# A change to a kernel

A Trainium2 kernel in raw Bass. Each change is traced through the code before it is run; then its result is given, and at the end why.

## The inputs

From the reference program:

~~~python
D_MODEL = 2048
BATCH = 1
SEQ = 512
DEPTH = 1
DEC_BATCH = 1
DEC_SEQ = 64
PAST_LEN = 512
CHUNK = 64
LEFT_CHUNKS = 8
ATT_WINDOW = LEFT_CHUNKS * CHUNK
BAND = ATT_WINDOW + CHUNK
D_ATT = D_MODEL // 2
D_SSM = D_MODEL - D_ATT
HEAD_DIM = 64
N_ATT_HEADS = D_ATT // HEAD_DIM
REL_CLIP = 2 * CHUNK
SSM_GROUP = 16
N_SSM_GROUPS = D_SSM // SSM_GROUP
SSM_STATE = 64
PEER_HEADS = 8
PEER_TOPK = 16
N_KEYS = 128
N_EXPERTS = N_KEYS * N_KEYS
PEER_DKEY = 256
PEER_DHALF = PEER_DKEY // 2
PEER_BLOCK = 128
DN_ALPHA = (2.0 * DEPTH) ** 0.25
DN_BETA = (8.0 * DEPTH) ** -0.25
LN_EPS = 1e-5
RMS_EPS = 1e-6
kernel_name = 'hybrid_stream_encoder_chunkattn_s5_peer_step'
~~~

The reference program's inputs, by name, type and shape:

~~~text
x_prompt: float32 [1, 512, 2048]
x_sample: float32 [1, 64, 2048]
cache_attn_k: float32 [1, 1, 512, 16, 64]
cache_attn_v: float32 [1, 1, 512, 16, 64]
state_ssm_re: float32 [1, 1, 64, 64]
state_ssm_im: float32 [1, 1, 64, 64]
w_in: float32 [1, 2048, 4096]
rel_bias: float32 [1, 16, 257]
norm_attn_g: float32 [1, 1024]
ssm_a_re: float32 [1, 64, 64]
ssm_a_im: float32 [1, 64, 64]
ssm_log_dt: float32 [1, 64]
ssm_b_re: float32 [1, 64, 64, 16]
ssm_b_im: float32 [1, 64, 64, 16]
ssm_c_re: float32 [1, 64, 16, 64]
ssm_c_im: float32 [1, 64, 16, 64]
ssm_d: float32 [1, 64, 16]
ssm_glu_w: float32 [1, 64, 16, 16]
ssm_glu_b: float32 [1, 64, 16]
norm_ssm_g: float32 [1, 1024]
w_out: float32 [1, 2048, 2048]
ln1_g: float32 [1, 2048]
ln1_b: float32 [1, 2048]
peer_wq: float32 [1, 2048, 2048]
peer_keys: float32 [1, 8, 2, 128, 128]
peer_u: float32 [1, 16384, 2048]
peer_v: float32 [1, 16384, 2048]
ln2_g: float32 [1, 2048]
ln2_b: float32 [1, 2048]
~~~

## The kernel

This version passes the check below. Parts that the changes do not touch are left out, as marked.

~~~python
import math
from contextlib import ExitStack
import numpy as np
import concourse.bass as bass
from concourse import mybir
F32 = mybir.dt.float32
U32 = mybir.dt.uint32
ALU = mybir.AluOpType
ACT = mybir.ActivationFunctionType
AX = mybir.AxisListType
P = 128
D = 2048
KT = D // P
TP, TS = 512, 64
T = TP + TS
# ... lines 16 to 24 left out
C = CP + CS
GP = GRP // 2
NW = SL + 1
SLOTS = CP + 1 + CS + 1
PH, TOPK, NKEY = 8, 16, 128
# ... lines 30 to 41 stand in the diff
LOWEST = -3.0e38
MAGIC = 12582912.0
C1 = 6.28125
# ... lines 45 to 47 left out
class Chain:
    def __init__(self, eng, sem):
        self.eng, self.sem, self.n = eng, sem, 0
# ... lines 51 to 54 left out
    def zero(self):
        if self.n:
            self.eng.sem_clear(self.sem)
        self.n = 0
def build(nc, a, o):
    ctx = ExitStack()
    with ctx:
        sem = lambda name: ctx.enter_context(nc.semaphore(name))
        arena = ctx.enter_context(nc.sbuf_tensor("arena", [P, 53120], F32))
        bank = [ctx.enter_context(nc.psum_tensor(f"bank{i}", [P, 512], F32)) for i in range(4)]
        acc = ctx.enter_context(nc.psum_tensor("acc", [P, 2048], F32))
        gtp = [acc[:, 1024 + 512 * j:1280 + 512 * j] for j in range(2)]
        def at(off, n, parts=P):
            return arena[0:parts, off:off + n]
        X, UV, G, Q, K, V, R = 0, 9216, 14336, 18944, 23552, 28160, 32768
        W, TB, Z = 37504, 41600, 45696
# ... lines 71 to 80 left out
        ident = at(Z, P)
# ... lines 82 to 85 left out
        eps_ln, eps_rms, halfpi = (at(Z + 432 + i, 1) for i in range(3))
# ... lines 87 to 102 left out
        slots = (E6, E6 + 768, W, W + 768)
# ... lines 104 to 119 left out
        yT = at(R, 8 * T).rearrange("p (m t) -> p m t", m=8)
        yTs = at(R, 8 * T).rearrange("p (m s c) -> p m s c", m=8, s=SL)
        sq = [at(G + 576 * j, T) for j in range(2)]
        gt = [at(G + 1152 + 576 * j, T) for j in range(2)]
# ... lines 124 to 162 stand in the diff
        tscr = nc.dram_tensor("toeplitz_scratch", [GP, P, 2, P], F32).ap()
# ... lines 164 to 169 stand in the diff
        slab_done = sem("slab_done")
        slab_out = sem("slab_out")
        u_stored, u_moved = sem("u_stored"), sem("u_moved")
# ... lines 173 to 190 left out
        outs = sem("outputs_stored")
# ... lines 192 to 200 left out
            sem(n) for n in ("sq_ready", "sq_used", "ms_done", "rt_done", "cat_ready"))
        ln_in, xt_in, xin_free, mt_done, res_ready, var_ready, sd_ready, nb_ready, xh_ready, x1_ready, x1t_done, x1t_out = (
# ... lines 203 to 220 stand in the diff
            def slabs(first, count, src=None):
                src = first if src is None else src
                with sp.Fori(0, count // 2) as i:
                    for j in range(2):
                        sp.wait_ge(slab_done, first + 2 * i + j + 1)
                        sp.dma_start(wring[j].rearrange("p k c -> p (k c)"),
                                     a["w"][bass.ds(src + 2 * i + j, 1)].rearrange("a p n -> (a p) n")
                                     ).then_inc(w_in[j], 16)
            sp.dma_start(xT, a["x_t"].rearrange("(k p) t -> p k t", p=P)).then_inc(x_in, 16)
# ... lines 230 to 254 left out
            with sp.Fori(0, NPAIR // 2) as i:
                for b in range(2):
# ... lines 257 to 261 left out
                    sp.dma_start(Mb[b], mscr[bass.ds(2 * m, 2)].rearrange("h p c -> p h c")).then_inc(a_in[b], 16)
            slabs(32, 16)
            sp.wait_ge(cat_ready, 2)
            sp.dma_start(lng, a["ln1_g"].partition_broadcast(P)).then_inc(ln_in, 16)
            sp.dma_start(lnb, a["ln1_b"].partition_broadcast(P)).then_inc(ln_in, 16)
            def tokens(t):
                t0, n = TILES[t]
                for r0 in range(0, P, n):
                    sp.dma_start(xin[r0:r0 + n], a["x_tok"][t0:t0 + n, :]).then_inc(xt_in, 16)
            tokens(0)
# ... lines 272 to 296 stand in the diff
            pool.dma_start(kext.rearrange("(g a) h n -> (a h) g n", a=8)[:, :, 0:7 * SG],
                           zer.rearrange("p (g n) -> p g n", g=8)).then_inc(zeros_stored, 16)
# ... lines 299 to 302 left out
            pool.sem_inc(bias_done, 1)
# ... lines 304 to 306 left out
            def ca_round(i):
                for b in range(2):
# ... lines 309 to 314 left out
                    for r, (w1, c1, w2, c2) in enumerate(((Wr, Cr, NWi, Ci), (NWi, Cr, Wr, Ci))):
                        link(nc.gpsimd.tensor_tensor(tP[0], wv(w1), cvv(c1), ALU.mult))
                        link(nc.gpsimd.tensor_tensor(tP[1], wv(w2), cvv(c2), ALU.mult))
                        for g2 in range(2):
                            s = slice(64 * g2, 64 * g2 + 64)
                            dst = CAz[b][s, r, g2, :].rearrange("p (k h) -> p k h", k=NW)
# ... lines 321 to 341 left out
            with pool.Fori(0, NPAIR // 2) as i:
                for b in range(2):
# ... lines 344 to 348 left out
                    pool.sem_inc(qz_ready, 1)
                    pool.wait_ge(vt_done, m + 1)
                    link(nc.gpsimd.tensor_copy(vs, qkv[:, bass.ds(16 * T + m * T, T)]))
                    pool.sem_inc(vs_ready, 1)
                link.zero()
# ... lines 354 to 408 stand in the diff
            act.sem_inc(slab_out, 2)
            act.sem_inc(pt_out, 2)
            act.sem_inc(gt_ready, 1)
            act.sem_inc(k_out, 1)
            act.sem_inc(s_out, 1)
            act.sem_inc(y_out, 4)
            act.sem_inc(vt_out, 1)
            act.sem_inc(o_out, 1)
# ... lines 417 to 513 left out
            with act.Fori(0, NPAIR // 2) as i:
                for b in range(2):
# ... lines 516 to 528 left out
                    for u in range(NU):
# ... lines 530 to 533 left out
                        src = acc[:, 512 * (u % 2):512 * (u % 2) + 512]
# ... lines 535 to 549 left out
            for m in range(8):
# ... lines 551 to 554 left out
                nc.scalar.activation(gt[m % 2][:, TP:T], bank[2 + m % 2][:, 0:TS], ACT.Sigmoid,
                                     bias=glub[:, m:m + 1]).then_inc(sig_done, 1)
            act.wait_ge(o_out, NPAIR + 1)
            for n in range(16):
                src = attT[:, n, :] if n < 8 else yT[:, n - 8, :]
# ... lines 560 to 564 left out
            for n in range(2):
                act.wait_ge(ms_done, n + 1)
                nc.scalar.activation(rs[n][:, 0:TP], bank[n][:, :], ACT.Sqrt, bias=eps_rms, scale=1.0 / 1024)
                nc.scalar.activation(rs[n][:, TP:T], bank[2 + n][:, 0:TS], ACT.Sqrt, bias=eps_rms,
                                     scale=1.0 / 1024).then_inc(rt_done, 1)
            act.wait_ge(kv_out, 32)
            def mixed(first, group):
                c0, width = GROUPS[group]
                with act.Fori(0, 8) as i:
                    for b in range(2):
                        act.wait_ge(slab_done, first + 2 * i + b + 3)
                        nc.scalar.copy(at(K, KT * T)[:, bass.ds((2 * i + b) * T + c0, width)],
                                       bank[b][:, 0:width]).then_inc(slab_out, 1)
            def ln1(t):
                n = TILES[t][1]
                t0 = TILES[t][0]
                act.wait_ge(var_ready, t + 1)
                nc.scalar.activation(lnr[:, 0:1], bna[:, 1:2], ACT.Sqrt, bias=eps_ln).then_inc(sd_ready, 1)
                act.wait_ge(nb_ready, t + 1)
                nc.scalar.activation(xhat, xhat, ACT.Identity, bias=lnr[:, 1:2], scale=lnr[:, 0:1]).then_inc(xh_ready, 1)
                for c in range(4):
# ... lines 586 to 611 stand in the diff
            scores(0)
            mixed(64, 1)
            gates(0)
# ... lines 615 to 647 stand in the diff
            tt, ts_, stt = nc.vector.tensor_tensor, nc.vector.tensor_scalar, nc.vector.scalar_tensor_tensor
            dve.sem_inc(sc_used, 2)
# ... lines 650 to 807 left out
            def norm(xv, var, sd, nb, xh, ready, t):
                for c in range(4):
                    ins = nc.vector.bn_stats(bns[:, c, :], xv[:, 512 * c:512 * c + 512])
                link(ins)
                nc.vector.bn_aggr(bna, bns.rearrange("p a b -> p (a b)")).then_inc(var, 1)
                dve.wait_ge(sd, t + 1)
                link(nc.vector.reciprocal(lnr[:, 0:1], lnr[:, 0:1]))
                stt(lnr[:, 1:2], bna[:, 0:1], -1.0, lnr[:, 0:1], ALU.mult, ALU.mult).then_inc(nb, 1)
                dve.wait_ge(xh, t + 1)
            dve.wait_ge(ln_in, 32)
            def ln1(t):
# ... lines 819 to 822 left out
                ins.then_inc(res_ready, 1)
                dve.wait_ge(res_ready, t + 1)
# ... lines 825 to 856 stand in the diff
                link(nc.vector.tensor_copy(pos2, pu))
                full = [P, PH, TOPK, TOPK]
                eq = onehot(t)
                e4 = eq.rearrange("p (h k j) -> p h k j", h=PH, k=TOPK)
                for c in range(2):
# ... lines 862 to 878 stand in the diff
                link(tt(wts[:, t * KK:(t + 1) * KK].rearrange("p (h k) -> p h k", h=PH), rv,
                        hs8.unsqueeze(2).to_broadcast([P, PH, TOPK]), ALU.mult))
# ... lines 881 to 967 stand in the diff
            def carrier():
                mm(bank[2][:, 400:402], ident, ident[:, 0:2], start=True, stop=True)
            pe.sem_inc(slab_done, 2)
            pe.sem_inc(k_done, 2)
            pe.sem_inc(s_done, 2)
            pe.sem_inc(pair_done, 2)
            pe.sem_inc(vt_done, 1)
            pe.sem_inc(pt_done, 2)
            pe.sem_inc(o_done, 2)
# ... lines 977 to 1125 left out
            def ln1(t):
                t0, n = TILES[t]
# ... lines 1128 to 1134 left out
                pe.wait_ge(x1_ready, t + 1)
                for c in range(4):
                    if 4 * t + c >= 2:
# ... lines 1138 to 1144 stand in the diff
                if t:
                    pe.wait_ge(score_out, t)
                for c in range(4):
                    for q in range(4):
                        for r0 in range(0, P, n):
                            ins = mm(bank[c][r0:r0 + n, P * q:P * q + P], qpT[:, 4 * c + q, t0:t0 + n],
                                     keysT[:, 4 * c + q, :], start=True, stop=True)
                    ins.then_inc(score_done, 1)
            mixed(32, 0)
            pe.wait_ge(slab_out, 50)
            ln1(0)
# ... lines 1156 to 1162 stand in the diff
            pe.wait_ge(slab_out, 82)
            for t in range(1, NT):
                ln1(t)
# ... lines 1166 to 1199 stand in the diff
    tok = np.concatenate([f["x_prompt"][0], f["x_sample"][0]], axis=0)
    slab = lambda w: w.reshape(KT, P, -1, P).transpose(2, 1, 0, 3).reshape(-1, P, D)
    w_in = slab(f["w_in"][0])
# ... lines 1203 to 1205 left out
    return {
# ... lines 1207 to 1214 left out
        "ident": np.eye(P, dtype=np.float32), "ident2": np.tile(np.eye(TS, dtype=np.float32), (2, 2)),
# ... lines 1216 to 1220 left out
        "ck": f["cache_attn_k"][0, 0].reshape(TP, NPAIR, P).transpose(1, 2, 0),
        "cv": f["cache_attn_v"][0, 0].reshape(4, P, NPAIR, P).transpose(2, 1, 0, 3).reshape(NPAIR, P, TP),
# ... lines 1223 to 1228 stand in the diff
    from concourse.bass_utils import run_bass_kernel_spmd
    nc = bacc.Bacc("TRN2", target_bir_lowering=False, num_devices=1)
# ... lines 1231 to 1239 left out
    got = run_bass_kernel_spmd(nc, [arrays], core_ids=[0]).results[0]
# ... lines 1241 to 1247 left out
~~~

## The check

Each version is built for the chip and then run in the instruction-level simulator with its race detector on. The run must end, and the outputs must be finite and agree with the reference within bounds. A version can fail by a data race, a semaphore race, a deadlock, NaN or inf, wrong values, a read of memory that it has not written, or a refusal by the build. The simulator fills memory that was never written with NaN and refuses most reads of bytes that still belong to an earlier tile.

## Change 1, to the kernel above

~~~diff
--- before.py
+++ after.py
@@ -30,12 +30,16 @@
 KK = PH * TOPK
 TILES = [(0, P), (P, P), (2 * P, P), (3 * P, P), (4 * P, TS)]
 NT = len(TILES)
+GROUPS = [(0, P), (P, T - P)]
 STEPS = [KK, KK, KK, KK, KK // 2]
-GROUPS = [(0, P), (P, T - P)]
-FIRST = 28
-DURING = 2 * (NT - 1)
-LEAD = 24
-RING = 4
+NG = 2
+S0 = NG * P
+NSD = T - S0
+EB = 128
+UR, VR = 4, 4
+EC = 16
+EAHEAD = 32
+LN2_AT = {1: 0, 3: 1, 9: 2, 17: 3}
 ALPHA = 2.0 ** 0.25
 LN_EPS, RMS_EPS = 1e-5, 1e-6
 NEG = -1e30
@@ -124,39 +128,46 @@
         rs = [at(G + 2304 + 576 * j, T) for j in range(2)]
         attT = at(Q, 8 * T).rearrange("p (m t) -> p m t", m=8)
         mixT = at(K, KT * T).rearrange("p (m t) -> p m t", m=KT)
-        x1 = at(X, NT * D).rearrange("p (t d) -> p t d", t=NT)
         xin = at(X + 10240, D)
         xhat = at(X + 12288, D)
         lng, lnb = at(G, D), at(G + 2048, D)
         qpT = mixT
-        scored = lambda t: at(Q if t else X + 10240, D)
-        onehot = lambda t: at(R if t else X + 12288, D)
-        ur = [at(b, D) for b in (TB, TB + 2048, X + 10240, X + 12288)]
-        vr = [at(b, D) for b in (W, W + 2048, Q + 2048, R + 2048)]
+        x1s = [at(X, D), at(X + 2048, D), at(X + 8192, D), at(X + 8192, D), at(X + 8192, D)]
+        x1f = [at(X, D), at(X + 2048, D), at(Q, D), at(Q + 2048, D), at(R, D)]
+        accB = at(X + 8192, D)
+        x1T = lambda k: (attT if k < 8 else yT)[:, k % 8, :]
+        scored = lambda t: at(G if t else X + 10240, D)
+        onehot = lambda t: at(G + 2048 if t else X + 12288, D)
+        sstage = lambda t: at(X + 10240 + 2048 * (t % 2), D)
+        ur = [at(b, D) for b in (X + 4096, X + 6144, TB, TB + 2048)]
+        vr = [at(K + 2048 * j, D) for j in range(VR)] + ur
+        ud = [at(b, D).rearrange("p (k e) -> p k e", k=KT) for b in (W, W + 2048, X + 10240, X + 12288)]
+        astg = [at(K + 8192 + NSD * j, NSD) for j in range(2)]
         F0 = Z + 448
         keysT = at(F0, 2048).rearrange("p (m n) -> p m n", m=16)
+        idxe = at(F0 + 512, NSD).bitcast(U32)
         dots, wts = (at(F0 + 2048 + 640 * i, 640) for i in range(2))
         idx = at(F0 + 3328, 640).bitcast(U32)
         F1 = F0 + 3968
-        sh, sh2 = at(F1, 256), at(F1 + 256, 256)
+        sh2 = at(F1, 256)
         hv = at(F1 + 512, 32)
         hi = at(F1 + 544, 32).bitcast(U32)
-        cv = at(F1 + 576, 16)
-        ci = at(F1 + 592, 16).bitcast(U32)
         i12 = at(F1 + 608, 256).rearrange("p (c h k) -> p c h k", c=2, h=PH)
         topv = at(F1 + 864, 128).rearrange("p (h k) -> p h k", h=PH)
         topp = at(F1 + 992, 128).bitcast(U32)
         pos2 = at(F1 + 1120, 256)
         row = [at(F1 + 1376 + 128 * i, 128) for i in range(2)]
         hs8 = at(F1 + 1632, 8)
-        stage = [at(F1 + 1640 + j, 1).bitcast(U32) for j in range(2 * RING)]
         bns = at(F1 + 1648, 24).rearrange("p (a b) -> p a b", a=4)
         bna = at(F1 + 1672, 2)
         lnr = at(F1 + 1674, 2)
         ident2 = at(F1 + 1704, P)
         cand, cand2 = (at(F1 + 1832 + 256 * i, 256) for i in range(2))
-        diag = [at(F1 + 2344 + P * j, P) for j in range(4)]
-        assert F1 + 2344 + 4 * P <= 53120
+        gl = at(F1 + 2344, 128)
+        rowg = [at(F1 + 2472, 128)] + [at(F0 + 128 * i, 128) for i in range(4)]
+        tokoff = at(F1 + 2600, 3)
+        assert F1 + 2603 <= 53120
+        bk = bank + [acc[:, 512 * j:512 * j + 512] for j in range(4)]
         uscr = nc.dram_tensor("u_scratch", [1024, SL, C], F32).ap()
         yscr = nc.dram_tensor("y_scratch", [1024, SL, C], F32).ap()
         kext = nc.dram_tensor("kernel_scratch", [GRP, SG, 15 * SG], F32).ap()
@@ -164,6 +175,9 @@
         cscr = nc.dram_tensor("c_scratch", [GP, P, 2, 2, P], F32).ap()
         escr = nc.dram_tensor("distance_scratch", [H, EXT], F32).ap()
         mscr = nc.dram_tensor("bias_scratch", [H, P, BW], F32).ap()
+        x1scr = nc.dram_tensor("x1_scratch", [NT - NG, P, D], F32).ap()
+        sscr = nc.dram_tensor("score_scratch", [NT - NG, P, D], F32).ap()
+        ascr = nc.dram_tensor("expert_scratch", [EB * P * NSD, 1], F32).ap()
         ssm_in, consts_in = sem("ssm_in"), sem("consts_in")
         x_in = sem("x_in")
         w_in = [sem(f"w_in{j}") for j in range(2)]
@@ -203,18 +217,33 @@
             sem(n) for n in ("ln_in", "xt_in", "xin_free", "mt_done", "res_ready", "var_ready", "sd_ready",
                              "nb_ready", "xh_ready", "x1_ready", "x1t_done", "x1t_out"))
         keys_in, ln2_in = sem("keys_in"), sem("ln2_in")
-        score_done, score_out, score_used = sem("score_done"), sem("score_out"), sem("score_used")
+        score_done, score_out = sem("score_done"), sem("score_out")
+        sc_stored, sc_in = sem("scores_stored"), sem("scores_in")
         gx, ge = sem("gate_logits"), sem("gate_exp")
         idx_ready = sem("idx_ready")
-        u_got = [sem(f"u_got{j}") for j in range(RING)]
-        v_got = [sem(f"v_got{j}") for j in range(RING)]
+        u_got = [sem(f"u_got{j}") for j in range(UR)]
+        v_got = [sem(f"v_got{j}") for j in range(VR + UR)]
+        e_got = [sem(f"e_got{j}") for j in range(4)]
         u_used, v_used = sem("u_used"), sem("v_used")
         dots_ready, act_ready, wts_ready = sem("dots_ready"), sem("act_ready"), sem("wts_ready")
-        diag_ready = sem("diag_ready")
-        ffn_done, ffn_read = sem("ffn_done"), sem("ffn_read")
+        x1_stored, x1_in, x1_scaled = sem("x1_stored"), sem("x1_in"), sem("x1_scaled")
+        ud_in = [sem(f"ud_in{j}") for j in range(4)]
+        ud_used, a_out = sem("ud_used"), sem("a_out")
+        a_st = [sem(f"a_stored{j}") for j in range(2)]
+        fin4, comb = sem("last_tile_summed"), sem("halves_combined")
         var2, sd2, nb2, xh2, y_ready = sem("var2"), sem("sd2"), sem("nb2"), sem("xh2"), sem("y_ready")
         dve_chain, act_chain, pool_chain = sem("dve_chain"), sem("act_chain"), sem("pool_chain")
         NU = 10
+        def vplace(v):
+            t = min(v // KK, NT - 1)
+            return t, v - t * KK
+        def vslot(v):
+            return v % VR if v < NG * KK else v % (VR + UR)
+        def vturn(v):
+            same = [w for w in range(v + 1) if vslot(w) == vslot(v)]
+            return len(same), same[-2] if len(same) > 1 else None
+        NV = sum(STEPS)
+        NE = sum(STEPS[NG:])
         block = ctx.enter_context(nc.Block())
         @block.sync
         def _(sp):
@@ -272,25 +301,51 @@
             slabs(48, 16)
             sp.dma_start(keysT.rearrange("p m n -> p (m n)"), a["keys_t"]).then_inc(keys_in, 16)
             sp.dma_start(ident2, a["ident2"]).then_inc(keys_in, 16)
-            slabs(64, 16, src=32)
-            sp.wait_ge(u_used, FIRST + RING)
-            for t in range(1, NT):
+            sp.dma_start(tokoff, a["tok_off"]).then_inc(keys_in, 16)
+            slabs(64, 8, src=32)
+            sp.wait_ge(idx_ready, 1)
+            tokens(1)
+            slabs(72, 8, src=40)
+            for t in range(2, NT):
                 sp.wait_ge(xin_free, t)
                 tokens(t)
             slabs(80, 16, src=48)
-            sp.wait_ge(x1_ready, NT)
+            def experts_in(b, j):
+                sp.dma_start(ud[b].rearrange("p k e -> p (k e)"),
+                             a["ut"][bass.ds(j, 1)].rearrange("a p n -> (a p) n")).then_inc(ud_in[b], 16)
+            def products_out(b, j):
+                sp.wait_ge(a_out, 8 + j + 1)
+                sp.dma_start(ascr.rearrange("(j p t) o -> j p (t o)", p=P, t=NSD)[bass.ds(j, 1)].rearrange(
+                    "a p t -> (a p) t"), astg[b % 2]).then_inc(a_st[b % 2], 16)
+            for b in range(4):
+                if b < 2:
+                    sp.wait_ge(slab_done, 98)
+                else:
+                    sp.wait_ge(sc_stored, 16 * (NT - NG))
+                experts_in(b, b)
+            with sp.Fori(1, EB // 4) as i:
+                for b in range(4):
+                    sp.wait_ge(ud_used, 4 * i + b - 3)
+                    experts_in(b, 4 * i + b)
+                    products_out(b, 4 * i + b - 4)
+            for b in range(4):
+                products_out(b, EB - 4 + b)
+            sp.wait_ge(ud_used, EB)
+            sp.wait_ge(x1_stored, 16 * (NT - NG))
+            for t in range(NG, NT):
+                n = TILES[t][1]
+                sp.dma_start(x1f[t][0:n], x1scr[t - NG, 0:n, :]).then_inc(x1_in, 16)
+            sp.wait_ge(idx_ready, NT)
             sp.dma_start(lng, a["ln2_g"].partition_broadcast(P)).then_inc(ln2_in, 16)
             sp.dma_start(lnb, a["ln2_b"].partition_broadcast(P)).then_inc(ln2_in, 16)
             for t, (t0, n) in enumerate(TILES):
                 sp.wait_ge(y_ready, t + 1)
-                sp.dma_start(o["y"][t0:t0 + n, :], x1[0:n, t, :]).then_inc(outs, 16)
+                sp.dma_start(o["y"][t0:t0 + n, :], x1f[t][0:n]).then_inc(outs, 16)
             sp.wait_ge(outs, 16 * (NT + 1))
             sp.wait_ge(kv_out, 32)
         @block.gpsimd
         def _(pool):
             link = Chain(pool, pool_chain)
-            pool.sem_inc(u_used, RING)
-            pool.sem_inc(v_used, RING)
             pool.wait_ge(ext_done, 1)
             pool.dma_start(escr, ext).then_inc(ext_stored, 16)
             pool.wait_ge(zero_done, 1)
@@ -354,55 +409,65 @@
             pool.wait_ge(y_stored, 16 * SL)
             pool.dma_start(yT, yscr.rearrange("(m p) s c -> p m (s c)", p=P)).then_inc(y_moved, 16)
             link.zero()
-            table = {0: a["peer_u"], 1: a["peer_v"]}
-            def fetch(kind, t, step, slot):
-                ring, got = ((ur, u_got), (vr, v_got))[kind]
-                s = stage[RING * kind + slot]
-                link(nc.gpsimd.tensor_copy(s, idx[:, bass.ds(t * KK + step, 1)]))
+            def u_row(s):
+                if s >= UR:
+                    pool.wait_ge(u_used, s - UR + 1)
                 pool.indirect_dma_start(
-                    out=ring[slot], out_offset=None, in_=table[kind],
-                    in_offset=bass.IndirectOffsetOnAxis(ap=s, axis=0)).then_inc(got[slot], 16)
-            def rows_of(tu, u0, nu, tv, v0, nv):
-                turns = max(nu, nv) // 8
-                with pool.Fori(0, turns) as i:
-                    for j in range(8):
-                        for kind, t, s0, per in ((0, tu, u0, nu // turns), (1, tv, v0, nv // turns)):
-                            if per == 0 or j * per % 8:
-                                continue
-                            jj = j * per // 8
-                            pool.wait_ge((u_used, v_used)[kind], t * KK + s0 + per * i + jj + 1)
-                            fetch(kind, t, s0 + per * i + jj, jj % RING)
-                    link.zero()
+                    out=ur[s % UR], out_offset=None, in_=a["peer_u"],
+                    in_offset=bass.IndirectOffsetOnAxis(ap=idx[:, s:s + 1], axis=0)).then_inc(u_got[s % UR], 16)
+            def v_row(v):
+                t, s = vplace(v)
+                before = vturn(v)[1]
+                if before is not None:
+                    pool.wait_ge(v_used, before + 1)
+                elif vslot(v) >= VR:
+                    pool.wait_ge(u_used, NG * KK)
+                pool.indirect_dma_start(
+                    out=vr[vslot(v)], out_offset=None, in_=a["peer_v"],
+                    in_offset=bass.IndirectOffsetOnAxis(ap=idx[:, t * KK + s:t * KK + s + 1], axis=0)
+                    ).then_inc(v_got[vslot(v)], 16)
+            def e_products(e):
+                q = e // EC
+                if e % EC == 0 and q >= 4:
+                    pool.wait_ge(act_ready, NG + q - 3)
+                pool.indirect_dma_start(
+                    out=dots[:, S0 + e:S0 + e + 1], out_offset=None, in_=ascr,
+                    in_offset=bass.IndirectOffsetOnAxis(ap=idxe[:, e:e + 1], axis=0)).then_inc(e_got[q % 4], 16)
+            def scores_in(t):
+                pool.wait_ge(idx_ready, t)
+                pool.wait_ge(sc_stored, 16 * (NT - NG))
+                pool.dma_start(scored(t), sscr[t - NG]).then_inc(sc_in, 16)
             pool.wait_ge(idx_ready, 1)
-            rows_of(0, 0, FIRST - FIRST % 8, 0, 0, 0)
-            for j in range(FIRST % 8):
-                s0 = FIRST - FIRST % 8 + j
-                pool.wait_ge(u_used, s0 + 1)
-                fetch(0, 0, s0, j)
-            link.zero()
-            pool.wait_ge(u_used, FIRST + RING)
-            with pool.Fori(0, DURING // 2) as i:
-                for j in range(2):
-                    pool.wait_ge(u_used, FIRST + 2 * i + j + RING - 1)
-                    fetch(0, 0, FIRST + 2 * i + j, j)
-                link.zero()
-            pool.wait_ge(x1_ready, NT)
-            pool.wait_ge(u_used, FIRST + DURING + RING)
-            with pool.Fori(0, (KK - FIRST - DURING) // RING) as i:
-                for j in range(RING):
-                    step = FIRST + DURING + RING * i + j
-                    pool.wait_ge(u_used, step + 1)
-                    fetch(0, 0, step, j)
-                link.zero()
-            pool.wait_ge(score_out, 2)
-            rows_of(0, 0, 0, 0, 0, LEAD)
+            for s in range(KK):
+                u_row(s)
+            pool.wait_ge(score_out, NT)
+            for v in range(32):
+                v_row(v)
             pool.wait_ge(idx_ready, 2)
-            rows_of(1, 0, KK - LEAD, 0, LEAD, KK - LEAD)
-            rows_of(1, KK - LEAD, LEAD, 0, 0, 0)
-            for seg in range(2, NT + 1):
-                if seg < NT:
-                    pool.wait_ge(idx_ready, seg + 1)
-                rows_of(seg, 0, STEPS[seg] if seg < NT else 0, seg - 1, 0, STEPS[seg - 1])
+            u_row(KK)
+            scores_in(2)
+            for i in range(32):
+                for j in range(4):
+                    if i or j:
+                        u_row(KK + 4 * i + j)
+                    if j < 3:
+                        v_row(32 + 3 * i + j)
+                if i == 16:
+                    scores_in(3)
+            scores_in(4)
+            for v in range(KK, KK + 112):
+                v_row(v)
+            pool.wait_ge(a_st[0], 16 * EB // 2)
+            pool.wait_ge(a_st[1], 16 * EB // 2)
+            for k in range(16):
+                v_row(KK + 112 + k)
+                e_products(2 * k)
+                e_products(2 * k + 1)
+            pool.wait_ge(idx_ready, NT)
+            for k in range(NE):
+                v_row(NG * KK + k)
+                if EAHEAD + k < NE:
+                    e_products(EAHEAD + k)
         @block.scalar
         def _(act):
             link = Chain(act, act_chain)
@@ -586,26 +651,53 @@
                     act.wait_ge(x1t_done, 4 * t + c + 1)
                     for q in range(4):
                         f = 4 * c + q
-                        dst = (attT if f < 8 else yT)[:, f % 8, t0:t0 + n]
-                        ins = nc.scalar.copy(dst, bank[c % 2][:, P * q:P * q + n])
+                        ins = nc.scalar.copy(x1T(f)[:, t0:t0 + n], bank[c % 2][:, P * q:P * q + n])
                     ins.then_inc(x1t_out, 1)
+                if t >= NG:
+                    act.dma_start(x1scr[t - NG, 0:n, :], x1s[t][0:n]).then_inc(x1_stored, 16)
             def scores(t):
+                dst = sstage(t) if t >= NG else scored(t)
+                if t == 4:
+                    act.wait_ge(sc_stored, 32)
                 for c in range(4):
                     act.wait_ge(score_done, 4 * t + c + 1)
-                    if t and c == 0:
-                        act.wait_ge(score_used, t)
-                    ins = nc.scalar.copy(scored(t)[:, 512 * c:512 * c + 512], bank[c][:, :])
+                    ins = nc.scalar.copy(dst[:, 512 * c:512 * c + 512], bank[c][:, :])
                 ins.then_inc(score_out, 1)
+                if t >= NG:
+                    act.wait_ge(score_out, t + 1)
+                    act.dma_start(sscr[t - NG], dst).then_inc(sc_stored, 16)
             def gates(t):
                 act.wait_ge(gx, t + 1)
-                nc.scalar.activation(row[0], row[0], ACT.Exp).then_inc(ge, 1)
-            def diags(t, k0, k1):
-                src = ident if TILES[t][1] == P else ident2
-                with act.Fori(k0 // 4, k1 // 4) as i:
-                    for j in range(4):
-                        act.wait_ge(v_used, t * KK + 4 * i + j + 1)
-                        nc.scalar.activation(diag[j], src, ACT.Copy,
-                                             scale=wts[:, bass.ds(t * KK + 4 * i + j, 1)]).then_inc(diag_ready, 1)
+                nc.scalar.activation(rowg[t], rowg[t], ACT.Exp).then_inc(ge, 1)
+            def activated(t):
+                act.wait_ge(dots_ready, t + 1)
+                if t:
+                    act.wait_ge(wts_ready, t)
+                nc.scalar.activation(gl, dots[:, t * KK:(t + 1) * KK], ACT.Gelu).then_inc(act_ready, 1)
+                nc.scalar.activation(x1f[t], x1f[t], ACT.Copy, scale=ALPHA).then_inc(x1_scaled, 1)
+            def chunk(q):
+                act.wait_ge(e_got[q % 4], 16 * EC * (q // 4 + 1))
+                act.wait_ge(wts_ready, max(NG, NG + q - 7))
+                nc.scalar.activation(gl[:, EC * (q % 8):EC * (q % 8) + EC], dots[:, S0 + EC * q:S0 + EC * q + EC],
+                                     ACT.Gelu).then_inc(act_ready, 1)
+            def scaled(t):
+                n = TILES[t][1]
+                act.wait_ge(x1_in, 16 * (NT - NG))
+                nc.scalar.activation(x1f[t][0:n], x1f[t][0:n], ACT.Copy, scale=ALPHA).then_inc(x1_scaled, 1)
+            def products(lo, hi_):
+                with act.Fori(lo // 8, hi_ // 8) as i:
+                    for b in range(8):
+                        act.wait_ge(ud_used, 8 * i + b + 1)
+                        if not (lo == 0 and b < 2):
+                            act.wait_ge(a_st[b % 2], 64 * i + 16 * (b // 2))
+                        nc.scalar.copy(astg[b % 2], bk[b][:, 0:NSD]).then_inc(a_out, 1)
+            def ln2(t):
+                n = TILES[t][1]
+                act.wait_ge(var2, t + 1)
+                nc.scalar.activation(lnr[0:n, 0:1], bna[0:n, 1:2], ACT.Sqrt, bias=eps_ln[0:n]).then_inc(sd2, 1)
+                act.wait_ge(nb2, t + 1)
+                nc.scalar.activation(x1f[t][0:n], x1f[t] if t < 4 else acc[0:n, :], ACT.Identity, bias=lnr[0:n, 1:2],
+                                     scale=lnr[0:n, 0:1]).then_inc(xh2, 1)
             mixed(32, 0)
             ln1(0)
             mixed(48, 0)
@@ -615,33 +707,28 @@
             for t in range(1, NT):
                 ln1(t)
             mixed(80, 1)
-            scores(1)
-            for seg in range(NT + 1):
-                if seg:
-                    act.wait_ge(wts_ready, seg)
-                first = LEAD if seg == 1 else 0
-                half = STEPS[seg - 1] // 2 + (LEAD + 8 if seg == 1 else 0)
-                if seg == 1:
-                    diags(0, 0, LEAD)
-                    gates(1)
-                if seg and seg + 1 < NT:
-                    scores(seg + 1)
-                if seg:
-                    diags(seg - 1, first, half)
-                if seg and seg + 1 < NT:
-                    gates(seg + 1)
-                if seg:
-                    diags(seg - 1, half, STEPS[seg - 1])
-                if seg < NT:
-                    n = STEPS[seg]
-                    act.wait_ge(dots_ready, seg + 1)
-                    nc.scalar.activation(row[1][:, 0:n], dots[:, seg * KK:seg * KK + n], ACT.Gelu).then_inc(act_ready, 1)
-                if seg:
-                    act.wait_ge(var2, seg)
-                    nc.scalar.activation(lnr[:, 0:1], bna[:, 1:2], ACT.Sqrt, bias=eps_ln).then_inc(sd2, 1)
-                    act.wait_ge(nb2, seg)
-                    nc.scalar.activation(x1[:, seg - 1, :], x1[:, seg - 1, :], ACT.Identity, bias=lnr[:, 1:2],
-                                         scale=lnr[:, 0:1]).then_inc(xh2, 1)
+            for t in range(1, NT):
+                scores(t)
+            activated(0)
+            act.sem_inc(a_out, 8)
+            products(0, 8)
+            products(8, 104)
+            for t in range(1, NT - 1):
+                gates(t)
+            activated(1)
+            products(104, EB)
+            gates(NT - 1)
+            scaled(2)
+            chunk(0)
+            chunk(1)
+            for c in range(NE // EC):
+                if c in (6, 14):
+                    scaled(3 + (c > 6))
+                if c + 2 < NE // EC:
+                    chunk(c + 2)
+                if c in LN2_AT:
+                    ln2(LN2_AT[c])
+            ln2(4)
         @block.vector
         def _(dve):
             link = Chain(dve, dve_chain)
@@ -825,32 +912,27 @@
                 dve.sem_inc(xin_free, 1)
                 norm(xhat, var_ready, sd_ready, nb_ready, xh_ready, x1_ready, t)
                 link(tt(xhat, xhat, lng, ALU.mult))
-                tt(x1[:, t, :], xhat, lnb, ALU.add).then_inc(x1_ready, 1)
-            def head(t, h):
-                s, s2 = sh, sh2
-                link(nc.vector.tensor_copy(s, scored(t)[:, bass.ds(h * 256, 256)]))
-                for c in range(2):
-                    v, ix = hv[:, 16 * c:16 * c + 16], hi[:, 16 * c:16 * c + 16]
-                    sc_, sc2 = s[:, P * c:P * c + P], s2[:, P * c:P * c + P]
-                    top16(v, ix, sc_, sc2)
-                cd = cand.rearrange("p (a b) -> p a b", a=TOPK)
-                link(tt(cd, hv[:, 0:16].unsqueeze(2).to_broadcast([P, TOPK, TOPK]),
-                        hv[:, 16:32].unsqueeze(1).to_broadcast([P, TOPK, TOPK]), ALU.add))
-                top16(cv, ci, cand, cand2)
-                for c in range(2):
-                    link(nc.vector.tensor_copy(i12[:, c, bass.ds(h, 1), :].rearrange("p h k -> p (h k)"),
-                                               hi[:, 16 * c:16 * c + 16]))
-                link(nc.vector.tensor_copy(topv[:, bass.ds(h, 1), :].rearrange("p h k -> p (h k)"), cv))
-                link(nc.vector.tensor_copy(topp[:, bass.ds(h * 16, 16)], ci))
+                if t > NG:
+                    dve.wait_ge(x1t_done, 4 * t)
+                    dve.wait_ge(x1_stored, 16 * (t - NG))
+                tt(x1s[t], xhat, lnb, ALU.add).then_inc(x1_ready, 1)
             def top16(v, ix, x, x2):
                 link(nc.vector.max(v[:, 0:8], x))
                 link(nc.vector.max_index(ix[:, 0:8], v[:, 0:8], x))
                 link(nc.vector.match_replace(x2, v[:, 0:8], x, LOWEST))
                 link(nc.vector.max(v[:, 8:16], x2))
                 link(nc.vector.max_index(ix[:, 8:16], v[:, 8:16], x2))
-            HEAD = 1 + 15 + 1 + 4
-            def decode(t):
-                dve.sem_inc(score_used, 1)
+            def head(t, h):
+                for c in range(2):
+                    top16(hv[:, 16 * c:16 * c + 16], hi[:, 16 * c:16 * c + 16],
+                          scored(t)[:, 256 * h + P * c:256 * h + P * c + P], sh2[:, P * c:P * c + P])
+                link(nc.vector.tensor_copy(i12[:, :, h, :], hi.rearrange("p (c k) -> p c k", c=2)))
+                cd = cand.rearrange("p (a b) -> p a b", a=TOPK)
+                link(tt(cd, hv[:, 0:16].unsqueeze(2).to_broadcast([P, TOPK, TOPK]),
+                        hv[:, 16:32].unsqueeze(1).to_broadcast([P, TOPK, TOPK]), ALU.add))
+                top16(topv[:, h, :], topp[:, 16 * h:16 * h + 16], cand, cand2)
+                link.zero()
+            def decode(t, between):
                 pu = pos2.bitcast(U32)
                 link(nc.vector.tensor_scalar(pu[:, 0:KK], topp, 4, None, ALU.logical_shift_right))
                 link(nc.vector.tensor_scalar(pu[:, KK:2 * KK], topp, 15, None, ALU.bitwise_and))
@@ -862,17 +944,32 @@
                     pc = pos2[:, KK * c:KK * c + KK].rearrange("p (h k) -> p h k", h=PH)
                     link(tt(e4, pc.unsqueeze(3).to_broadcast(full),
                             iota.unsqueeze(1).unsqueeze(1).to_broadcast(full), ALU.is_equal))
+                    between()
                     link(tt(e4, e4, i12[:, c].unsqueeze(2).to_broadcast(full), ALU.mult))
+                    between()
                     link(nc.vector.reduce_sum(row[c], eq.rearrange("p (k j) -> p k j", j=TOPK), AX.X))
+                    between()
                 link(stt(idx[:, t * KK:(t + 1) * KK], row[0], float(NKEY), row[1], ALU.mult, ALU.add))
                 if STEPS[t] < KK:
                     link(nc.vector.tensor_copy(idx[TS:P, t * KK:t * KK + STEPS[t]],
                                                idx[TS:P, t * KK + STEPS[t]:(t + 1) * KK]))
+                if t >= NG:
+                    flat = pos2[:, 0:KK]
+                    off = tokoff[:, t - NG:t - NG + 1]
+                    link(stt(flat, row[0], float(NKEY), row[1], ALU.mult, ALU.add))
+                    e0, n = KK * (t - NG), STEPS[t]
+                    if n == KK:
+                        link(ts_(idxe[:, e0:e0 + KK], flat, float(NSD), off, ALU.mult, ALU.add))
+                    else:
+                        link(ts_(idxe[0:TS, e0:e0 + n], flat[0:TS, 0:n], float(NSD), off[0:TS], ALU.mult, ALU.add))
+                        link(ts_(idxe[TS:P, e0:e0 + n], flat[TS:P, n:KK], float(NSD), off[TS:P], ALU.mult, ALU.add))
+                tt(rowg[t].rearrange("p (h k) -> p h k", h=PH), topv, topv[:, :, 0:1].to_broadcast([P, PH, TOPK]),
+                   ALU.subtract).then_inc(gx, 1)
+                dve.wait_ge(gx, t + 1)
                 dve.sem_inc(idx_ready, 1)
-                rv = row[0].rearrange("p (h k) -> p h k", h=PH)
-                tt(rv, topv, topv[:, :, 0:1].to_broadcast([P, PH, TOPK]), ALU.subtract).then_inc(gx, 1)
+                link.zero()
             def gate(t):
-                rv = row[0].rearrange("p (h k) -> p h k", h=PH)
+                rv = rowg[t].rearrange("p (h k) -> p h k", h=PH)
                 dve.wait_ge(ge, t + 1)
                 link(nc.vector.reduce_sum(hs8, rv, AX.X))
                 link(nc.vector.reciprocal(hs8, hs8))
@@ -881,87 +978,137 @@
                 if STEPS[t] < KK:
                     link(nc.vector.tensor_copy(wts[TS:P, t * KK:t * KK + STEPS[t]],
                                                wts[TS:P, t * KK + STEPS[t]:(t + 1) * KK]))
-            def dot(t, i4, j):
-                before = t * (KK // RING) + (DURING // 4 if j < 2 else -(DURING // 4))
-                dve.wait_ge(u_got[j], 16 * (before + i4 + 1))
-                stt(ur[j], ur[j], 1.0, x1[:, t, :], ALU.mult, ALU.mult,
-                    accum_out=dots[:, bass.ds(t * KK + RING * i4 + j, 1)]).then_inc(u_used, 1)
-            def dots0(lo, hi_, slots):
-                with dve.Fori(0, (hi_ - lo) // slots) as i:
-                    for j in range(slots):
-                        step = lo + slots * i + j
-                        if slots == 2:
-                            count = FIRST // RING + (lo - FIRST) // 2 + i + 1
-                        elif lo:
-                            count = FIRST // RING + (DURING // 2 if j < 2 else 0) + i + 1
-                        else:
-                            count = i + 1
-                        dve.wait_ge(u_got[j], 16 * count)
-                        stt(ur[j], ur[j], 1.0, x1[:, 0, :], ALU.mult, ALU.mult,
-                            accum_out=dots[:, bass.ds(step, 1)]).then_inc(u_used, 1)
+                link.zero()
+            def dot(s):
+                dve.wait_ge(u_got[s % UR], 16 * (s // UR + 1))
+                stt(ur[s % UR], ur[s % UR], 1.0, x1s[s // KK], ALU.mult, ALU.mult,
+                    accum_out=dots[:, s:s + 1]).then_inc(u_used, 1)
+            def add_row(v):
+                t, s = vplace(v)
+                slot = vslot(v)
+                dve.wait_ge(v_got[slot], 16 * vturn(v)[0])
+                w = wts[:, t * KK + s:t * KK + s + 1]
+                if s == 0:
+                    dve.wait_ge(x1_scaled, t + 1)
+                if s == 1:
+                    ins = ts_(accB, vr[slot], w, None, ALU.mult)
+                else:
+                    if s:
+                        dve.wait_ge(v_used, v - 1)
+                    held = accB if s % 2 else x1f[t]
+                    ins = stt(held, vr[slot], w, held, ALU.mult, ALU.add)
+                ins.then_inc(v_used, 1)
+            def weighted(t):
+                dve.wait_ge(u_used, (t + 1) * KK)
+                dve.sem_inc(dots_ready, 1)
+                dve.wait_ge(act_ready, t + 1)
+                wv_ = wts[:, t * KK:(t + 1) * KK]
+                link(tt(wv_, wv_, gl, ALU.mult))
+                dve.sem_inc(wts_ready, 1)
+            def weighted_chunk(q):
+                dve.wait_ge(act_ready, NG + q + 1)
+                wv_ = wts[:, S0 + EC * q:S0 + EC * q + EC]
+                link(tt(wv_, wv_, gl[:, EC * (q % 8):EC * (q % 8) + EC], ALU.mult))
+                dve.sem_inc(wts_ready, 1)
+            def summed(t):
+                dve.wait_ge(v_used, min((t + 1) * KK, NV))
+                link(tt(x1f[t], x1f[t], accB, ALU.add))
+            def ln2(t, between):
+                n = TILES[t][1]
+                xv = x1f[t] if t < 4 else acc[0:n, :]
+                for c in range(4):
+                    ins = nc.vector.bn_stats(bns[0:n, c, :], xv[:, 512 * c:512 * c + 512])
+                link(ins)
+                nc.vector.bn_aggr(bna[0:n], bns[0:n].rearrange("p a b -> p (a b)")).then_inc(var2, 1)
+                between()
+                dve.wait_ge(sd2, t + 1)
+                link(nc.vector.reciprocal(lnr[0:n, 0:1], lnr[0:n, 0:1]))
+                dve.wait_ge(var2, t + 1)
+                stt(lnr[0:n, 1:2], bna[0:n, 0:1], -1.0, lnr[0:n, 0:1], ALU.mult, ALU.mult).then_inc(nb2, 1)
+                between()
+                dve.wait_ge(xh2, t + 1)
+                y = x1f[t][0:n]
+                link(tt(y, y, lng[0:n], ALU.mult))
+                tt(y, y, lnb[0:n], ALU.add).then_inc(y_ready, 1)
+                link.zero()
+            nothing = lambda: None
             ln1(0)
             dve.wait_ge(score_out, 1)
             link.zero()
-            with dve.Fori(0, PH) as h:
+            for h in range(PH):
                 head(0, h)
-                link.zero()
-            decode(0)
-            dots0(0, FIRST, RING)
+            decode(0, nothing)
+            for s in range(40):
+                dot(s)
             gate(0)
-            dve.wait_ge(u_used, FIRST + RING)
             for t in range(1, NT):
                 ln1(t)
-                dots0(FIRST + 2 * t - 2, FIRST + 2 * t, 2)
-            for seg in range(NT + 1):
-                if seg < NT:
-                    more = seg + 1 < NT
-                    link.zero()
-                    if seg == 0:
-                        dots0(FIRST + DURING, KK, RING)
-                    else:
-                        if more:
-                            dve.wait_ge(score_out, seg + 2)
-                        with dve.Fori(0, PH) as h:
-                            if more:
-                                head(seg + 1, h)
-                            for q in range(2):
-                                for j in range(RING):
-                                    dot(seg, 2 * h + q, j)
-                            if more:
-                                link.zero()
-                        if more:
-                            decode(seg + 1)
-                            gate(seg + 1)
-                        if STEPS[seg] == KK:
-                            with dve.Fori(16, 32) as i:
-                                for j in range(RING):
-                                    dot(seg, i, j)
-                    n = STEPS[seg]
-                    dve.wait_ge(u_used, seg * KK + n + RING)
-                    dve.sem_inc(dots_ready, 1)
-                    dve.wait_ge(act_ready, seg + 1)
-                    wv_ = wts[:, seg * KK:seg * KK + n]
-                    link(tt(wv_, wv_, row[1][:, 0:n], ALU.mult))
-                    dve.sem_inc(wts_ready, 1)
-                    if seg == 0:
-                        dve.wait_ge(score_out, 2)
-                        link.zero()
-                        with dve.Fori(0, PH) as h:
-                            head(1, h)
-                            link.zero()
-                        decode(1)
-                        gate(1)
-                if seg:
-                    t = seg - 1
-                    if t == 0:
+                link.zero()
+                for s in range(32 + 8 * t, 40 + 8 * t):
+                    dot(s)
+            for s in range(72, KK):
+                dot(s)
+            weighted(0)
+            rows = iter(range(NV))
+            add_next = lambda: add_row(next(rows))
+            dve.wait_ge(score_out, 2)
+            for h in range(PH):
+                for _ in range(3):
+                    add_next()
+                head(1, h)
+            decode(1, add_next)
+            add_next()
+            add_next()
+            def overlapped(i):
+                for j in range(4):
+                    dot(KK + 4 * i + j)
+                    if j < 3:
+                        add_next()
+            dve.wait_ge(keys_in, 48)
+            for t in range(2, 4):
+                for i in range(16):
+                    overlapped(16 * (t - 2) + i)
+                    if i == 3:
+                        dve.wait_ge(sc_in, 16 * (t - 1))
+                    if 4 <= i < 12:
+                        head(t, i - 4)
+                    if i == 12:
+                        decode(t, nothing)
+            for t in range(1, NT - 1):
+                gate(t)
+            summed(0)
+            weighted(1)
+            for _ in range(4):
+                add_next()
+            dve.wait_ge(sc_in, 16 * (NT - NG))
+            for h in range(PH):
+                head(4, h)
+                for _ in range(6):
+                    add_next()
+            decode(4, add_next)
+            for _ in range(KK - 4 - 48 - 6):
+                add_next()
+            summed(1)
+            gate(4)
+            dve.wait_ge(ud_used, EB)
+            link(nc.vector.memset(x1f[4][TS:P], 0.0))
+            for c in range(NE // EC):
+                weighted_chunk(c)
+                for _ in range(EC - (6 if c in LN2_AT else 0)):
+                    add_next()
+                if c in LN2_AT:
+                    if c == min(LN2_AT):
                         dve.wait_ge(ln2_in, 32)
-                    dve.wait_ge(ffn_done, seg)
-                    xv = x1[:, t, :]
-                    link(stt(xv, xv, ALPHA, acc[:, :], ALU.mult, ALU.add))
-                    dve.sem_inc(ffn_read, 1)
-                    norm(xv, var2, sd2, nb2, xh2, y_ready, t)
-                    link(tt(xv, xv, lng, ALU.mult))
-                    tt(xv, xv, lnb, ALU.add).then_inc(y_ready, 1)
+                    def few():
+                        for _ in range(3):
+                            add_next()
+                    ln2(LN2_AT[c], few)
+                if c in (7, 15):
+                    summed(2 + (c > 7))
+            summed(4)
+            dve.sem_inc(fin4, 1)
+            dve.wait_ge(comb, 1)
+            ln2(4, nothing)
         @block.tensor
         def _(pe):
             mm = nc.tensor.matmul
@@ -1138,7 +1285,7 @@
                         pe.wait_ge(x1t_out, 4 * t + c - 1)
                     for q in range(4):
                         f = 4 * c + q
-                        ins = nc.tensor.transpose(bank[c % 2][:, P * q:P * q + P], x1[:, t, P * f:P * f + P], ident)
+                        ins = nc.tensor.transpose(bank[c % 2][:, P * q:P * q + P], x1s[t][:, P * f:P * f + P], ident)
                     ins.then_inc(x1t_done, 1)
             def scores(t):
                 t0, n = TILES[t]
@@ -1156,7 +1303,7 @@
             pe.wait_ge(x1t_out, 4)
             mixed(48, 0)
             pe.wait_ge(slab_out, 66)
-            pe.wait_ge(keys_in, 32)
+            pe.wait_ge(keys_in, 48)
             scores(0)
             pe.wait_ge(score_out, 1)
             mixed(64, 1)
@@ -1166,34 +1313,26 @@
             pe.wait_ge(x1t_out, 4 * NT)
             mixed(80, 1)
             pe.wait_ge(slab_out, 98)
-            for seg in range(NT + 1):
-                if seg + 1 < NT:
-                    scores(seg + 1)
-                if seg:
-                    t = seg - 1
-                    turns = STEPS[t] // RING
-                    if t:
-                        pe.wait_ge(ffn_read, t)
-                    def step(i, j, first, final):
-                        k = t * KK + RING * i + j
-                        pe.wait_ge(diag_ready, k + 1)
-                        pe.wait_ge(v_got[j], 16 * (t * (KK // RING) + i + 1))
-                        for c in range(4):
-                            ins = mm(acc[:, 512 * c:512 * c + 512], diag[j], vr[j][:, 512 * c:512 * c + 512],
-                                     start=first, stop=final)
-                        ins.then_inc(v_used, 1)
-                    for j in range(RING):
-                        step(0, j, j == 0, False)
-                    with pe.Fori(1, turns - 1) as i:
-                        for j in range(RING):
-                            step(i, j, False, False)
-                    for j in range(RING):
-                        step(turns - 1, j, False, j == RING - 1)
-                    pe.wait_ge(v_used, t * KK + STEPS[t] + RING)
-                    pe.sem_inc(ffn_done, 1)
+            for t in range(1, NT):
+                scores(t)
+            pe.wait_ge(score_out, NT)
+            with pe.Fori(0, EB // 8) as i:
+                for b in range(8):
+                    pe.wait_ge(ud_in[b % 4], 32 * i + 16 * (b // 4) + 16)
+                    pe.wait_ge(a_out, 8 * i + b + 1)
+                    for k in range(KT):
+                        ins = mm(bk[b][:, 0:NSD], ud[b % 4][:, k, :], x1T(k)[:, S0:T], start=k == 0, stop=k == KT - 1)
+                    ins.then_inc(ud_used, 1)
+            pe.wait_ge(a_out, 8 + EB)
+            pe.wait_ge(fin4, 1)
+            for c in range(4):
+                ins = mm(acc[0:TS, 512 * c:512 * c + 512], ident2[:, 0:TS], x1f[4][:, 512 * c:512 * c + 512],
+                         start=True, stop=True)
+            ins.then_inc(comb, 1)
 _INS = ["x_t", "x_tok", "w", "a_re", "a_im", "log_dt", "h0_re", "h0_im", "b_re", "b_im", "c_re", "c_im",
         "rel_bias", "ident", "block", "iota", "ssm_d", "glu_b", "g_attn", "g_ssm", "glu_w", "ck", "cv",
-        "ln1_g", "ln1_b", "ln2_g", "ln2_b", "ident2", "keys_t", "peer_u", "peer_v"]
+        "ln1_g", "ln1_b", "ln2_g", "ln2_b", "ident2", "keys_t", "peer_u", "peer_v",
+        "ut", "tok_off"]
 _OUTS = {"y": (T, D), "k_t": (1024, T), "v_t": (1024, T), "h": (P, 128)}
 def _layouts(i):
     f = {k: np.asarray(v) for k, v in i.items()}
@@ -1223,6 +1362,8 @@
         "ln1_g": f["ln1_g"][0], "ln1_b": f["ln1_b"][0], "ln2_g": f["ln2_g"][0], "ln2_b": f["ln2_b"][0],
         "keys_t": f["peer_keys"][0].transpose(3, 0, 1, 2).reshape(P, 16 * NKEY),
         "peer_u": f["peer_u"][0], "peer_v": f["peer_v"][0],
+        "ut": f["peer_u"][0].reshape(EB, P, KT, P).transpose(0, 3, 2, 1).reshape(EB, P, D),
+        "tok_off": np.stack([np.arange(P), np.arange(P) + P, 2 * P + np.arange(P) % TS], axis=1).astype(np.float32),
     }
 def kernel(**inputs):
     import concourse.bacc as bacc
~~~

### Trace

1. Hunks in order.
   - Constants: GROUPS moved; new NG=2, S0=256, NSD=320, EB=128, UR=VR=4, EC=16, EAHEAD, LN2_AT; RING, LEAD, FIRST and DURING go.
   - Layout: x1 splits into x1s/x1f; accB, sstage, ud, astg, idxe, gl, rowg, tokoff and bk added; ur, vr, scored and onehot moved; DRAM x1scr, sscr and ascr added.
   - Semaphores: x1_stored, x1_in, x1_scaled, sc_stored, sc_in, ud_in, ud_used, a_out, a_st, e_got, fin4, comb; slot helpers.
   - SP: tokens(1) early, expert slabs in, products out, x1 reload.
   - Pool: static u, v and e gathers.
   - ACT: stores of x1 and scores, products, chunked Gelu.
   - DVE: head, decode, dot, add_row, ln2 rewritten.
   - PE: expert matmuls, ident2 fold; diag accumulation gone. Inputs ut and tok_off.

2. Space. The last name is `tokoff = at(F1 + 2600, 3)`. F0 = 45696+448 = 46144, F1 = 50112, so the end is 52715 of 53120. `astg` runs from 31744 to 32384, below R = 32768. `vr[0..3]` cover 23552 to 31744. Nothing spills.

3. rowg[1..4] and idxe lie on keysT. Can decode(1) overwrite keys that PE still reads? DVE calls `add_next()` before head(1,0). add_row(0) waits `v_got`, and Pool issues v_row(0) only after `pool.wait_ge(score_out, NT)`. ACT makes the fifth score_out increment after score_done 20, so PE has read all keys. The same chain frees qpT for vr. This closes.

4. u ring. Pool waits `u_used, s - UR + 1`: s=4 needs 1, s=128 needs 125. dot(128) waits u_got[0] at 16*33, the right turn. For v=256, vslot is 0, the predecessor 252 and the turn 65. v=260 takes a ur slot and waits u_used 256. Each slot has one DMA in flight per semaphore, as the Trainium skill's DMA page asks.

5. Can Pool and DVE lock up? Pool issues v 0..31, where row 31 needs v_used 28; DVE consumes 24 in head(1), 6 in decode(1) and 2 after, total 32. Pool then waits idx_ready 2, which needs 30 adds. In the 32 trips there are 96 more v rows, giving 128 on both sides. scores_in(3) sits after i=16 and needs decode(2), which DVE reaches after overlapped(12). DVE waits sc_in 32 after overlapped(19), when Pool has already passed it. Tile 1 adds 4+48+6+70 = 128. The tail adds 20 chunks of 16 = 320. No cycle.

6. Expert slabs. For j=8i+b PE waits ud_in[b%4] at 32i+16(b//4)+16: j=0 gives 16, j=4 gives 32, j=127 gives 512. SP reloads after ud_used j-3. PE waits a_out j+1, with 8 seeded. ACT waits a_st at 64i+16(b//2): j=2 gives 16, j=127 gives 1008, each being all earlier stores of that parity. Matmul output is [expert, token], matching `(j p t)`; ut is (EB, d, k, e). idxe = expert*320+off, at most about 5.24 million, exact in fp32 below 2^24. Values close.

7. Chunks. e_products at q=4 waits act_ready 3, the activation of chunk 0. chunk(8) waits wts_ready 3, the use of chunk 0 from gl slot 0. e_got[0] is awaited at 256 for q=0 and 512 for q=4, with no q=4 gather issued before chunk 0 passes. summed(2) follows c=7, at 128 rows; scaled(3) at ACT trip 6 comes before tile 3's first add at c=8. Closed.

8. Score staging. sstage(4) reuses sstage(2); ACT waits sc_stored 32, both stores then issued. ud[2] and ud[3] on the same bytes wait 48. Pool's reads of sscr also wait 48. Closed by those waits.

9. x1 staging: x1s[2], x1s[3], x1s[4] and accB are all `at(X + 8192, D)`. ACT issues `act.dma_start(x1scr[t - NG, 0:n, :], x1s[t][0:n]).then_inc(x1_stored, 16)` for t=2,3,4. DVE ln1(3) waits x1_stored 16 and ln1(4) waits 32, so those two overwrites are safe. What holds the next writer after t=4? That writer is add_row(1), `ts_(accB, vr[slot], w, None, ALU.mult)`, on all 128 partitions. It needs x1_stored 48 or something implying it.

10. Trace of add_row(1)'s waits. Directly: v_got[1] at 16. Before it in DVE order: x1_scaled 1, score_out 2, act_ready 1, and x1_stored 32 from ln1(4). Behind v_got: Pool's score_out 5 and idx_ready 1. Behind score_out 5: ACT's sc_stored 32. The only wait for 48 is `sp.wait_ge(x1_stored, 16 * (NT - NG))`, after ud_used EB, and it reaches DVE only later.

11. Does sc_stored 32 imply the x1 store finished? Those score stores follow it on the same ACT queue. The Trainium skill's DMA page states that completion is not FIFO per issuing engine, and that a same-queue DMA is no substitute for the completion semaphore. It does say that each SDMA engine's increment is strongly ordered after that engine's earlier writes, but the x1[4] store has 64 rows and its engines' increments are its own semaphore. By that page 64 and 128 rows both divide over 16 engines, so in practice the read is long finished before the write; that is timing and engine assignment, not a stated wait. A detector that demands a semaphore edge would report DMA read of X+8192 rows 0..63 against DVE write.

12. Last tile. x1f[4] rows 0..63 come from SP after ud_used 128; rows 64..127 are memset by DVE. The fold by ident2 into acc waits a_out 136 and fin4. ln2(4) reads acc after comb. Initialised and ordered.

13. Weighing. Counts, layouts and values hold. The one unclosed place is the store of x1s[4] against the first accB write, where 48 is never awaited and only same-queue ACT traffic stands between. It may go unreported if the detector treats that queue as ordered. Forecast: most likely a data race report at accB, with a pass the alternative.

Verdict before the run: it fails with a data race (chance of passing: 40 in 100).

### Result

The version passed the check. It also gave the right result on a Trainium2 chip.

## Why change 1 passed

A near version deadlocked:

~~~text
DeadlockException: Deadlock detected!
simulate(): machine quiescent with 10 timeline(s) still parked — deadlock:
  Core 0: DVE waits for an instruction of its own.
  The program has branches, so an instruction said to be still to come may never run.
  Core 0: DVE is stuck at I-8077 (TensorScalarPtr, kernel.py:998): v_used (Sem212) is 0 and must be >= 1. DVE I-8077 (TensorScalarPtr, kernel.py:998) would add 1, but DVE is stuck at it; 575 more instructions would add to it.
[cut]
~~~

From that version to this one:

~~~diff
--- before.py
+++ after.py
@@ -994,5 +994,6 @@
                     ins = ts_(accB, vr[slot], w, None, ALU.mult)
                 else:
-                    dve.wait_ge(v_used, max(v - 1, 1))
+                    if s:
+                        dve.wait_ge(v_used, v - 1)
                     held = accB if s % 2 else x1f[t]
                     ins = stt(held, vr[slot], w, held, ALU.mult, ALU.add)
~~~

The near version broke at the wait that `add_row` puts on its own engine's counter. Rows alternate between two accumulators, and each add reads the sum that row v-2 left. DVE therefore waits for `v_used` at v-1, which covers row v-2.

The first two rows of a tile have no such predecessor. Row s=1 starts `accB` with a plain multiply. Row s=0 adds to `x1f[t]`, which `dve.wait_ge(x1_scaled, t + 1)` orders. The lines `if s:` and `dve.wait_ge(v_used, v - 1)` therefore skip the wait at s=0, and from s=2 on they ask only for rows already issued: 1 at v=2, 126 at v=127.

The near version had `max(v - 1, 1)` with no test of s. At v=0 it asks for 1, and only `add_row` raises `v_used`. Its message says exactly this: `v_used` is 0, must be >= 1, and DVE is stuck at the instruction that would add 1. NV is 4*128+64 = 576, so 575 others remain.

On `accB`, ACT waits `sc_stored` 32 after queuing the x1 stores. The DMA page makes that increment land after each engine's earlier writes.

The trace in hindsight. Step 11 went wrong. It cited the strongly ordered increment, then dismissed it because the x1[4] store's "increments are its own semaphore". By the DMA page the order covers every earlier write from that SDMA engine, whichever semaphore counts it. It also treated the order as "engine assignment, not a stated wait", though the page gives the assignment: 64 and 128 rows both give k = 16, on the same 16 engines.

Only two score stores are issued before `act.wait_ge(sc_stored, 32)`, so 32 is their full count. It therefore implies that the earlier x1[4] store has finished. ACT then raises the fifth `score_out`, Pool waits for it before `v_row(0)`, and `add_row(1)` waits for `v_got`. Whether the race detector follows this same rule is not printed; it reported nothing.

Step 5 found no cycle, which was right, but counted rows between Pool and DVE and never checked that `add_row(0)` skips the `v_used` wait. Step 10 listed the waits of `add_row(1)` only. Step 13 carried the error of step 11 on: the place it calls unclosed is closed by the `sc_stored` chain, and its words that 48 is never awaited contradict step 10, since SP awaits 48 before it reloads x1.

To carry over. When an engine waits on a counter that only its own later instructions raise, evaluate the threshold at the first trip. When a DMA source is reused, check whether a later awaited DMA of the same queue, on the same SDMA engines, already implies its completion.
